# A change to a kernel

A Trainium2 kernel in raw Bass. Each change is traced through the code before it is run; then its result is given, and at the end why.

## The inputs

From the reference program:

~~~python
D_MODEL = 1024
BATCH = 1
SEQ = 256
DEPTH = 2
N_MIXERS = 2
CONV_WIDTH = 3
MLA_HEADS = 8
Q_LORA = 384
KV_LORA = 256
QK_NOPE = 128
QK_ROPE = 64
QK_HEAD = QK_NOPE + QK_ROPE
V_HEAD = 128
ROPE_THETA = 10000.0
ATTN_BLOCK = 128
PEER_HEADS = 8
PEER_KEYS = 128
PEER_EXPERTS = PEER_KEYS * PEER_KEYS
PEER_DKEY = 256
PEER_HALF = PEER_DKEY // 2
PEER_TOPK = 16
PEER_CHUNK = 128
NORM_EPS = 1e-6
kernel_name = "hybrid_shortconv_mla_peer_adaln"
_drawn_inputs = setup_inputs
def setup_inputs(seed: int = 0) -> dict:
    key = jax.random.key(seed)
    ks = jax.random.split(key, 24)
    f32 = jnp.float32
    n_conv = (DEPTH + N_MIXERS - 1) // N_MIXERS
    n_mla = DEPTH // N_MIXERS
    D = D_MODEL
    def nrm(k, shape, std):
        return jax.random.normal(k, shape, f32) * std
    def gain(k, shape):
        return 1.0 + 0.02 * jax.random.normal(k, shape, f32)
    x = jax.random.normal(ks[0], (BATCH, SEQ, D), f32)
    c = jax.random.normal(ks[1], (BATCH, D), f32)
    positions = jnp.broadcast_to(jnp.arange(SEQ, dtype=jnp.int32)[None, :], (BATCH, SEQ))
    return {
        "x": x,
        "c": c,
        "positions": positions,
        "tok_norm": gain(ks[2], (DEPTH, D)),
        "ch_norm": gain(ks[3], (DEPTH, D)),
        "ada_w": nrm(ks[4], (DEPTH, D, 6 * D), 0.5 * D ** -0.5),
        "ada_b": nrm(ks[5], (DEPTH, 6 * D), 0.02),
        "conv_in_w": nrm(ks[6], (n_conv, D, 3 * D), D ** -0.5),
        "conv_w": nrm(ks[7], (n_conv, CONV_WIDTH, D), CONV_WIDTH ** -0.5),
        "conv_out_w": nrm(ks[8], (n_conv, D, D), D ** -0.5),
        "mla_in_w": nrm(ks[9], (n_mla, D, Q_LORA + KV_LORA + QK_ROPE), D ** -0.5),
        "q_a_norm": gain(ks[10], (n_mla, Q_LORA)),
        "kv_a_norm": gain(ks[11], (n_mla, KV_LORA)),
        "q_b_w": nrm(ks[12], (n_mla, Q_LORA, MLA_HEADS * QK_HEAD), Q_LORA ** -0.5),
        "kv_b_w": nrm(ks[13], (n_mla, KV_LORA, MLA_HEADS * (QK_NOPE + V_HEAD)), KV_LORA ** -0.5),
        "q_norm": gain(ks[14], (n_mla, QK_HEAD)),
        "k_norm": gain(ks[15], (n_mla, QK_HEAD)),
        "mla_out_w": nrm(ks[16], (n_mla, MLA_HEADS * V_HEAD, D), (MLA_HEADS * V_HEAD) ** -0.5),
        "peer_q_w": nrm(ks[17], (DEPTH, D, PEER_HEADS * PEER_DKEY), D ** -0.5),
        "peer_subkeys": nrm(ks[18], (DEPTH, PEER_HEADS, 2, PEER_KEYS, PEER_HALF), PEER_HALF ** -0.5),
        "peer_u": nrm(ks[19], (DEPTH, PEER_EXPERTS, D), D ** -0.5),
        "peer_v": nrm(ks[20], (DEPTH, PEER_EXPERTS, D), 0.5),
    }
def setup_inputs(seed=0):
    import zlib
    import numpy as np
    out = dict(_drawn_inputs(seed))
    spreads = {}
    factors = {'tok_norm': 3.017,
     'ch_norm': 19.67,
     'q_a_norm': 8.0,
     'kv_a_norm': 8.0,
     'q_norm': 8.0,
     'k_norm': 8.0}
    for name, (base, spread) in spreads.items():
        noise = np.random.default_rng([zlib.crc32(name.encode()), seed]).standard_normal(out[name].shape)
        drawn = base * np.exp(spread * noise) if base else spread * noise
        out[name] = __import__('jax').numpy.asarray(drawn.astype(out[name].dtype))
    for name, factor in factors.items():
        out[name] = (out[name] * factor).astype(out[name].dtype)
    return out
~~~

## The kernel

This version passes the check below. Parts that the changes do not touch are left out, as marked.

~~~python
from contextlib import ExitStack
import numpy as np
import concourse.bass as bass
from concourse import mybir
F32 = mybir.dt.float32
F32R = mybir.dt.float32r
BF16 = mybir.dt.bfloat16
F16 = mybir.dt.float16
U32 = mybir.dt.uint32
I32 = mybir.dt.int32
ALU = mybir.AluOpType
ACT = mybir.ActivationFunctionType
AX = mybir.AxisListType
P = 128
D = 1024
KB = D // P
T = 256
TT = T // P
HEADS = 8
# ... lines 20 to 22 left out
KEYS, TOPK = 128, 16
PAIRS = 2 * HEADS
SEL = HEADS * TOPK
# ... lines 26 to 32 left out
QUART = KEYS // 4
AHEAD = QUART
GT = 16
DUP = 4
AFTER = (1, 2, 3, 5, 6, 7)
SEARCH = [p for h in range(HEADS) for p in [("q", 2 * h), ("q", 2 * h + 1)] + ([("u", AFTER.index(h))] if h in AFTER else [])]
EARLY = len(AFTER)
POOL_AHEAD = 6
# ... lines 41 to 51 stand in the diff
    n = AHEAD - EARLY - SCATTER
    return range((j - SCATTER) * FIRST // n, (j - SCATTER + 1) * FIRST // n)
QUAD = 4
CANDS = 64
CAND_ROWS = ((0, 0, 1, 16), (16, 1, 3, 8), (40, 4, 4, 4), (56, 8, 8, 1))
G_SCALE = 2.0 ** 14
NEG = -3.0e38
C_ID, C_ONE, C_MASK = 0, 128, 256
# ... lines 60 to 86 left out
PI_2 = float(np.float32(np.floor((TWO_PI - PI_1) * 2.0 ** 21) / 2.0 ** 21))
PI_3 = float(np.float32(TWO_PI - PI_1 - PI_2))
# ... lines 89 to 95 stand in the diff
        def sem(name):
            return ctx.enter_context(nc.semaphore(name))
        xT = sb("xT", [P, KB * T])
        con = sb("con", [P, C_N])
        vec = sb("vec", [P, V_N])
        eps = sb("eps", [P, 1])
        crow = sb("crow", [P, D])
# ... lines 103 to 112 left out
        arena = sb("arena", [P, 2 * QUART * T])
        ring_g = sb("ring_g", [P, AHEAD * T])
        iota = sb("iota", [P, KEYS], BF16)
        ia_t = sb("ia_t", [P, T * DUP], BF16)
        ib_t = sb("ib_t", [P, T * DUP], BF16)
        g32_t = sb("g32_t", [P, T])
# ... lines 119 to 126 left out
        zero = sb("zero", [P, P], F32R)
        ident_b = sb("ident_b", [P, P], BF16)
# ... lines 129 to 160 left out
        rot = arena[:, 11264:12288]
        sqk = arena[:, 12288:14336]
# ... lines 163 to 170 stand in the diff
        topv = arena[:, 0:TT * 2 * TOPK]
# ... lines 172 to 174 left out
        dec_f = [arena[:, 2048 + t * SEL * QUAD:2048 + (t + 1) * SEL * QUAD].bitcast(BF16) for t in range(TT)]
        keyx = arena[:, 12288:12288 + TT * SEL].bitcast(BF16)
        row_f = arena[:, 12544:12544 + TT * SEL]
        col_f = arena[:, 12800:12800 + TT * SEL]
        from_f = arena[:, 13056:13056 + TT * SEL]
# ... lines 180 to 187 stand in the diff
        best_v = arena[:, 10752:11008].rearrange("p (t n) -> p t n", t=TT)
        best_p = arena[:, 11008:11264].bitcast(U32).rearrange("p (t n) -> p t n", t=TT)
        gate = arena[:, 11264:11520].rearrange("p (t n) -> p t n", t=TT)
        dec_u = arena[:, 11520:12032].bitcast(U32).rearrange("p (x n) -> p x n", x=2)
        keys = arena[:, 8192:8192 + PAIRS * KEYS]
        yrow = arena[:, 0:TT * D]
        banks = lambda b, n: ctx.enter_context(nc.psum_tensor(f"bank{b}", [P, n * 512], F32))
# ... lines 195 to 198 left out
        STAT = ps[2]
        SC = ps[3:5]
        TR = ps[5:7]
# ... lines 202 to 207 stand in the diff
        VB = [ps[b] for b in (3, 4, 7, 1)]
# ... lines 209 to 214 left out
        ident = con[:, C_ID:C_ID + P]
# ... lines 216 to 230 left out
        ada1_landed = sem("ada1_landed")
# ... lines 232 to 242 stand in the diff
        rstd0_copied = sem("first_rstd_of_all_tokens_ready")
# ... lines 244 to 266 left out
        idx_copied = sem("chosen_experts_repeated")
# ... lines 268 to 270 left out
        gate_parts = sem("gate_parts_ready")
# ... lines 272 to 275 left out
        g_first = sem("first_parts_of_gates_copied")
# ... lines 277 to 281 left out
        w_mul = sem("weighted_gelu_ready")
# ... lines 283 to 329 left out
        def _(sp):
            def load(src, index, stage, j, unroll=0, it=0, width=D):
                slot, _, _, n = ring(stage, j, unroll, it)
                sp.wait_ge(lo_done, n)
# ... lines 334 to 337 left out
            def load_ada(n, row, slot):
                sp.wait_ge(ada_used, n + 1)
                sp.dma_start(ada[:, slot, :], ada_in[bass.ds(row, 1)].rearrange("o p n -> p (o n)")
                             ).then_inc(ada_landed[slot], 16)
            def load_experts(l):
# ... lines 343 to 345 left out
                if l == 0:
                    sp.dma_start(con[:, C_MASK:C_N], con_in[:, C_MASK:C_N]).then_inc(s_iota, 16)
                    sp.dma_start(iota_w, iota_in).then_inc(s_iota, 16)
                for j in range(AHEAD - EARLY):
                    load(u_in, k0 + EARLY + j, f"ahead{l}", j)
                def load_ada1(it, n):
                    if l == 0:
                        sp.wait_ge(ada1_used, it + (n + 1))
                        sp.dma_start(ada1[:], ada_in[bass.ds(it + (n + ADA_FIRST), 1)].rearrange("o p n -> p (o n)")
                                     ).then_inc(ada1_landed, 16)
                def mix_loads(q, it):
                    for e in range(4):
                        v = k0 + q * QUART + e
                        load(u_in, it * 4 + (v + AHEAD), f"mix{l}", 64 * q + 2 * e, 8, it)
                        load(v_in, it * 4 + v, f"mix{l}", 64 * q + 2 * e + 1, 8, it)
# ... lines 361 to 384 stand in the diff
                            load(v_in, it * 4 + (k0 + 3 * QUART + j), f"last{l}", j, 4, it)
                        load_ada1(it, 48)
                    if l == 0 and first == 0:
                        sp.wait_ge(g_done, 2 + BLOCKS)
                        sp.dma_start(posi, pos_in.partition_broadcast(P)).then_inc(s_pos, 16)
            sp.dma_start(crow[:], c_in.partition_broadcast(P)).then_inc(s_c, 16)
            load_ada(0, KB, 0)
            sp.dma_start(xT[:], xT_in).then_inc(s_const, 16)
            sp.dma_start(con[:, 0:C_MASK], con_in[:, 0:C_MASK]).then_inc(s_const, 16)
            sp.dma_start(vec[:], vec_in).then_inc(s_const, 16)
# ... lines 395 to 412 left out
            sp.dma_start(keys, key_in[0]).then_inc(s_key, 16)
# ... lines 414 to 425 left out
            sp.wait_ge(o_copied, HEADS)
            sp.dma_start(keys, key_in[1]).then_inc(s_key, 16)
            load_experts(1)
            for t in range(TT):
                for g in range(2):
                    sp.wait_ge(yt_added, 4 + 2 * t + g + 1)
                    part = lambda a: a.rearrange("p (k t) -> p k t", t=T)[:, 4 * g:4 * g + 4, t * P:(t + 1) * P]
                    sp.dma_start(part(out), part(xT[:])).then_inc(s_out, 16)
            sp.wait_ge(s_out, 64)
        @block.tensor
        def _(pe):
# ... lines 437 to 475 left out
            def conv_pair():
# ... lines 477 to 479 left out
                first, second = range(KB // 2), range(KB // 2, KB)
# ... lines 481 to 608 left out
            def peer(l):
# ... lines 610 to 629 left out
                def turn(t):
                    pe.wait_ge(dec_done, TT * l + t + 1)
                    for x in range(2):
                        chosen = eq[t].rearrange("p (n j) -> p n j", j=TOPK)[:, x * SEL:(x + 1) * SEL]
                        for j in range(TOPK):
                            pe.matmul(GB[t][:, x * P:(x + 1) * P], chosen[:, :, j], ident_b[:],
# ... lines 636 to 658 stand in the diff
                        for s in range(2):
                            j = 64 * q + 4 * s
                            wide_u_panel(l, f"mix{l}", j, 8, it, it * 4 + (96 * l + 32 * q + 2 * s + 1), PAN[0])
                            pe.wait_ge(wt_ready, it * 2 + (64 * l + 16 * q + s + 1))
                            v_panel(f"mix{l}", j + 1, 8, it, s, 0)
                            wide_u_panel(l, f"mix{l}", j + 2, 8, it, it * 4 + (96 * l + 32 * q + 2 * s + 2), PAN[1])
# ... lines 665 to 676 stand in the diff
                        pe.wait_ge(wt_ready, it * 2 + (64 * l + 48 + s + 1))
# ... lines 678 to 713 left out
            def spread_latent_rstd(n):
                pe.wait_ge(lat_rstd, n)
                for t in range(TT):
                    mm = pe.matmul(STAT[:, T + t * P:T + (t + 1) * P], rstd[:, 2 * n + t:2 * n + t + 1].broadcast_to([P, P]),
                                   ident, start=True, stop=True)
                mm.then_inc(lat_spread, 1)
            def attention():
# ... lines 721 to 725 left out
                def in_panel(j, bank):
                    product(bank[:, 0:T], wait_split("mla_in", j, 0, 0), 0, KB, 0).then_inc(pan_done, 1)
# ... lines 728 to 735 left out
                def head_panel(stage, j, bank, width, kb, acts):
                    slots = wait_split(stage, j, 0, 0)
                    product(bank[:, 0:T], slots, 0, kb, 0, acts)
                    product(bank[:, T:2 * T], slots, width, kb, 0, acts).then_inc(pan_done, 1)
# ... lines 740 to 778 left out
                def spread_key_rstd(n):
                    bank = BC[n]
# ... lines 781 to 860 left out
            pe.sem_inc(g_done, 2)
            pe.wait_ge(s_eps, 1)
            pe.sem_inc(u_summed, 2)
# ... lines 864 to 878 left out
        def _(act):
            def split_hi(stage, j, unroll=0, it=0):
# ... lines 881 to 884 left out
                nc.scalar.copy(w_hi[:, slot, 0:width], raw[:, slot, 0:width]).then_inc(hi_done, 1)
            def split_act(n, c0, width):
                act.wait_ge(f32_ready, n)
                nc.scalar.copy(act_hi[:, c0:c0 + width], lat[:, c0:c0 + width]).then_inc(act_hi_ready, 1)
# ... lines 889 to 899 left out
            def normalise(n, l, s0):
                for k in range(KB):
                    act.wait_ge(scaled, KB * (n - 1) + k + 1)
                    c = l * 48 + s0 * KB + k
                    nc.scalar.activation(act_hi[:, k * T:(k + 1) * T], act32[:, k * T:(k + 1) * T],
                                         ACT.Identity, bias=mod[:, c:c + 1]).then_inc(norm_hi, 1)
            def conv_high(k):
# ... lines 907 to 909 left out
                nc.scalar.copy(conv_act[0][k], conv_ps[k]).then_inc(conv_hi, 1)
# ... lines 911 to 917 left out
            def gelu(l, stage, j, unroll, it, bank, slot):
                act.wait_ge(pan_done, ring(stage, j, unroll, it)[3] + HI)
                nc.scalar.activation(ring_g[:, bass.ds(slot * T, T)], bank[:, 0:T], ACT.Gelu).then_inc(pan_read[l], 1)
            def copy_low(l, stage, j, unroll, it, bank, slot):
                act.wait_ge(pan_done, ring(stage, j, unroll, it)[3] + HI)
                nc.scalar.copy(ring_g[:, bass.ds(slot * T, T)], bank[:, T:2 * T]).then_inc(lo_copied, 1)
# ... lines 924 to 931 left out
            def copy_first(quarter, count, token0):
                act.wait_ge(g_done, count + 2)
                g = arena[:, quarter % 2 * QUART * T:(quarter % 2 + 1) * QUART * T].rearrange("p (a t) -> p a t", t=T)
                for n in range(2):
                    i = nc.scalar.copy(g[:, :, bass.ds(token0 + n * (GT // 2), GT // 2)],
                                       GB[n][:].rearrange("p (t x a) -> p x a t", x=2, a=QUART)[:, 0])
                i.then_inc(g_first, 1)
            def split_weighted(par, count):
# ... lines 940 to 947 stand in the diff
                warm(ACT.Gelu)
                for i, (kind, n) in enumerate(SEARCH):
                    split_hi(f"sel{l}", i + HI_LEAD)
                    if kind == "q":
                        act.wait_ge(pan_done, ring(f"sel{l}", i)[3] + HI)
                        nc.scalar.copy(q_sb[:, n % 2, :], PAN[i % 2][:, 0:T]).then_inc(pan_read[l], 1)
                    else:
                        gelu(l, f"sel{l}", i, 0, 0, PAN[i % 2], n)
                def turned(t):
# ... lines 957 to 959 left out
                    for n, to in enumerate((ia_t, ib_t)):
                        i = nc.scalar.copy(to[:, t * P * DUP:(t + 1) * P * DUP].rearrange("p (t r) -> p t r", r=DUP),
                                           GB[t][:, n * P:(n + 1) * P].unsqueeze(2).broadcast_to([P, P, DUP]))
                    i.then_inc(idx_copied, 1)
                    act.wait_ge(gate_parts, TT * l + t + 1)
                    for part, to in ((g_high, gh_t), (g_low, gl_t)):
# ... lines 966 to 982 stand in the diff
                        act.wait_ge(gate_in, l + 1)
                        nc.scalar.copy(keyx, top_i.rearrange("p t n -> p (t n)")).then_inc(keys_cast, 1)
                        nc.scalar.activation(gate, gate, ACT.Exp).then_inc(gate_exp, 1)
# ... lines 986 to 994 left out
                def split_part(part, ready, count, done):
                    act.wait_ge(ready, count)
                    nc.scalar.copy(part(wt_hi[:, 0, :]), part(w32[:])).then_inc(done, 1)
                def mix_body(q, it, end, by_matmul):
                        for s in range(2):
                            j = 64 * q + 4 * s
                            split_hi(f"mix{l}", j + HI_LEAD, 8, it)
                            copy_low(l, f"mix{l}", j, 8, it, PAN[0], it * 4 + 2 * s)
                            split_hi(f"mix{l}", j + 1 + HI_LEAD, 8, it)
                            act.wait_ge(u_summed, it * 4 + (96 * l + 32 * q + 2 * s + 3))
                            split_hi(f"mix{l}", j + 2 + HI_LEAD, 8, it)
                            gelu_sum(it * 4 + 2 * s)
                            if end and s:
                                split_part(most, w_most, 3 * l + q + 1, wt_hi_most)
                            copy_low(l, f"mix{l}", j + 2, 8, it, PAN[1], it * 4 + (2 * s + 1))
                            if by_matmul:
                                copy_first(q + 1, block_of(l, q, it, s), (it * 2 + s) * GT)
                            if end and s:
                                split_part(rest, w_mul, it * 2 + (64 * l + 16 * q + s + 2), wt_hi_ready)
                            else:
                                split_weighted(1 - s, it * 2 + (64 * l + 16 * q + s + 2))
                            act.wait_ge(u_summed, it * 4 + (96 * l + 32 * q + 2 * s + 4))
# ... lines 1017 to 1026 stand in the diff
                    for s in range(2):
                        if not (end and s and l):
# ... lines 1029 to 1036 left out
                for t in range(TT):
                    act.wait_ge(y_done, TT * l + t + 1)
                    nc.scalar.mul(yrow[:, 2 * t * 512:(2 * t + 1) * 512], YB[2 * t][:], 1.0 / G_SCALE).then_inc(y_copied[0], 1)
                    if l == 0 and t == 0:
                        split_hi(f"last{l}", 3 + HI_LEAD, 4, 7)
                if l == 0:
                    warm(ACT.Sqrt)
                    for t in range(TT):
                        for g in range(2):
# ... lines 1046 to 1051 stand in the diff
            act.wait_ge(s_const, 48)
            for t in range(TT):
# ... lines 1054 to 1058 left out
            nc.scalar.copy(rstd[:, T:2 * T], STAT[:, T:2 * T]).then_inc(rstd0_copied, 1)
# ... lines 1060 to 1062 left out
            for k in range(KB):
                act.wait_ge(by_rstd, 1 + k * 2 // KB)
                c = slice(k * T, (k + 1) * T)
                nc.scalar.activation(act32[:, c], act32[:, c], ACT.Copy, scale=gain[:, k:k + 1]).then_inc(by_gain, 1)
# ... lines 1067 to 1082 left out
            def root(sums, col, width, dims, done):
                nc.scalar.activation(rms[:, col:col + width], sums, ACT.Sqrt, bias=eps[:], scale=1.0 / dims).then_inc(done, 1)
# ... lines 1085 to 1088 left out
            def copy_keys(j):
                act.wait_ge(pan_done, ring("k_b", j)[3] + HI)
                c = slice(j * 2 * T, (j + 1) * 2 * T)
                nc.scalar.copy(kn[:, c], PAN[j % 2][:]).then_inc(evac["k_b"], 1)
# ... lines 1093 to 1106 left out
            for k in range(KVB):
                act.wait_ge(f32_ready, k + 1)
                nc.scalar.copy(kv_act[0][k], SC[k][:, 0:T]).then_inc(act_hi_ready, 1)
# ... lines 1110 to 1122 left out
            for k, count in ((0, 2), (2, 2), (1, 3)):
                act.wait_ge(f32_ready, KVB + count)
                nc.scalar.copy(norm_act[0][k], q_lat[k]).then_inc(act_hi_ready, 1)
# ... lines 1126 to 1142 left out
            for h in range(HEADS):
# ... lines 1144 to 1146 left out
                nc.scalar.activation(z, src, ACT.Copy, scale=con[:, c:c + 1]).then_inc(qz_ready, 1)
# ... lines 1148 to 1162 left out
            for i in range(HEADS + 3):
                if 2 <= i <= HEADS + 1:
                    act.wait_ge(p_tr, i - 1)
                    nc.scalar.copy(pT[:, i % 2, :], TR[i % 2][:, 0:384]).then_inc(p_copied, 1)
                if i < HEADS:
                    act.wait_ge(s_masked, i + 1)
                    for t, (c0, c1) in enumerate(((0, P), (P, 3 * P))):
                        e = nc.scalar.activation(s_sb[:, i % 3, c0:c1], s_sb[:, i % 3, c0:c1], ACT.Exp,
                                                 bias=smax[:, i % 3, t:t + 1], scale=rstd[:, 24 + 8 * t + i:25 + 8 * t + i],
                                                 accum_out=ssum[:, i % 3, t:t + 1])
                    e.then_inc(p_exp, 1)
                if i >= 3:
                    h = i - 3
                    act.wait_ge(o_done, h + 1)
                    nc.scalar.copy(act_hi[:, h * T:(h + 1) * T], (OV, STAT)[h % 2][:, 0:T]).then_inc(o_hi, 1)
# ... lines 1178 to 1180 left out
        def _(pool):
# ... lines 1182 to 1191 left out
            def select_panels(l):
                for j in range(len(SEARCH)):
# ... lines 1194 to 1200 stand in the diff
                c = slice(half * KB * T // 2, (half + 1) * KB * T // 2)
                by_block = lambda a: a.rearrange("p (k t) -> p k t", t=T)
                pool.tensor_tensor(by_block(act32[:, c]), by_block(xT[:, c]),
                                   rstd[:, T:2 * T].unsqueeze(1).broadcast_to([P, KB // 2, T]), ALU.mult).then_inc(by_rstd, 1)
            for j in range(24):
                split_lo("conv_in", j)
# ... lines 1207 to 1220 stand in the diff
            for j in range(7):
# ... lines 1222 to 1230 left out
        def _(dve):
# ... lines 1232 to 1252 left out
            def ada1_row(n, j):
                dve.wait_ge(ada1_landed, n * 16 + 16)
                dve.tensor_tensor_reduce(out=ada1[:], in0=ada1[:], in1=crow[:], scale=1.0, scalar=0.0, op0=ALU.mult,
                                         op1=ALU.add, accum_out=ada_sum[:, j:j + 1]).then_inc(ada1_used, 1)
# ... lines 1257 to 1264 left out
            def scale_x(n):
                dve.wait_ge(rstd_spread, n)
                for k in range(KB):
                    c = slice(k * T, (k + 1) * T)
                    dve.scalar_tensor_tensor(out=act32[:, c], in0=xT[:, c], scalar=gain[:, k:k + 1], in1=STAT[:, T:2 * T],
                                             op0=ALU.mult, op1=ALU.mult).then_inc(scaled, 1)
# ... lines 1271 to 1278 left out
            def add_to_x(stage, l, last_count, between=None):
                for j in range(KB):
                    wait_product(stage, j)
                    xk = xT[:, j * T:(j + 1) * T]
                    dve.scalar_tensor_tensor(out=xk, in0=PAN[j % 2][:, 0:T], scalar=mod[:, mod_col(l, 2) + j:mod_col(l, 2) + j + 1],
                                             in1=xk, op0=ALU.mult, op1=ALU.add).then_inc(evac[stage], 1)
# ... lines 1285 to 1296 left out
                dve.sem_inc(x_ready, 1)
# ... lines 1298 to 1321 left out
            def select(l):
# ... lines 1323 to 1325 left out
                def halves(h):
                    return [(SC[p][:, t * P:(t + 1) * P], tops[:, t, p, :],
                             top_i[:, t, (p * HEADS + h) * TOPK:(p * HEADS + h + 1) * TOPK],
                             work[:, (2 * p + t) * P:(2 * p + t + 1) * P]) for p in range(2) for t in tiles]
# ... lines 1330 to 1391 left out
                for t in tiles:
                    if t == 1:
                        dve.wait_ge(ranks_cast, l + 1)
                    place = dec_f[t].rearrange("p (n r) -> p n r", r=QUAD).unsqueeze(2).broadcast_to(
# ... lines 1396 to 1404 left out
                    grid = eq[t].rearrange("p (g k j) -> p g k j", g=2 * HEADS, k=TOPK)
# ... lines 1406 to 1408 left out
                    dve.sem_inc(dec_done, 1)
# ... lines 1410 to 1413 left out
            numbers = lambda a0, n: (iota[:, a0:a0 + n].rearrange("p (b r) -> p b r", r=DUP)
# ... lines 1415 to 1426 left out
            def add_gates(quarter, nth, token0):
                dve.wait_ge(g_first, nth)
                g = arena[:, quarter % 2 * QUART * T:(quarter % 2 + 1) * QUART * T].rearrange("p (a t) -> p a t", t=T)
                for n in range(2):
                    two = GB[n][:].rearrange("p (t x a) -> p x a t", x=2, a=QUART)
                    to = g[:, :, bass.ds(token0 + n * (GT // 2), GT // 2)]
                    i = dve.tensor_tensor(to, two[:, 1], to, ALU.add)
                i.then_inc(g_read, 1)
            def sum_products(nth, bank, slot):
                dve.wait_ge(lo_copied, nth)
                g = ring_g[:, bass.ds(slot * T, T)]
                dve.tensor_tensor(g, bank[:, 0:T], g, ALU.add).then_inc(u_summed, 1)
            def weigh(slot, key, count, gelus=0):
                dve.drain()
                dve.wait_ge(g_read, count)
                if gelus:
                    dve.wait_ge(u_gelu, gelus)
                dve.tensor_tensor(w32[:], ring_g[:, bass.ds(slot * T, 2 * T)], arena[:, bass.ds(key * T, 2 * T)],
                                  ALU.mult).then_inc(w_mul, 1)
# ... lines 1446 to 1456 left out
            def reduced(out_ap, shift):
# ... lines 1458 to 1463 left out
                for part, src, to in ((PI_1, ang, out_ap), (PI_2, out_ap, out_ap), (PI_3, out_ap, angle_a)):
                    dve.scalar_tensor_tensor(out=to, in0=angle_b, scalar=-part, in1=src, op0=ALU.mult, op1=ALU.add)
                    dve.drain()
                if shift:
                    dve.tensor_scalar(angle_a, angle_a, shift, None, ALU.add)
# ... lines 1469 to 1474 stand in the diff
                            dve.wait_ge(idx_copied, TT * l + g // (P // GT) + 1)
                        second_key_hots(g % 2, BLOCKS * l + g + 1, g * GT)
                        if g % (P // GT) == 0:
                            dve.wait_ge(gates_spread, TT * l + g // (P // GT) + 1)
                        first_key_hots(0, g % 2, g * GT)
# ... lines 1480 to 1489 stand in the diff
                    for s in range(2):
                        j = 64 * q + 4 * s
                        token0 = (it * 2 + s) * GT
                        split_lo(f"mix{l}", j + 1, 8, it)
                        if by_matmul:
                            second_key_hots(s, block_of(l, q, it, s), token0)
# ... lines 1496 to 1503 stand in the diff
                        split_lo(f"mix{l}", j + 3, 8, it)
                        if end and s:
                            split_part(most, wt_hi_most, 3 * l + q + 1)
# ... lines 1507 to 1517 stand in the diff
                        else:
                            split_weighted(1 - s, it * 2 + (64 * l + 16 * q + s + 2))
# ... lines 1520 to 1529 stand in the diff
                    gains(1, V_TOK + KB, 0)
                def last_body(it, end):
# ... lines 1532 to 1538 stand in the diff
                            split_weighted(1 - s, it * 2 + (64 * l + 48 + s + 2))
                        if l == 0 and s == 1 and not end:
                            ada1_row(it + 48, 0)
                            modulation(it + (ADA_FIRST + 48), 1)
                with dve.Fori(0, 7) as it:
                    last_body(it, False)
                last_body(7, True)
                for t in range(TT):
# ... lines 1547 to 1550 left out
                    dve.tensor_scalar(yrow[:, (2 * t + 1) * 512:(2 * t + 2) * 512], YB[2 * t + 1][:], 1.0 / G_SCALE, None,
                                      ALU.mult).then_inc(y_copied[1], 1)
# ... lines 1553 to 1562 left out
                dve.sem_inc(x_ready, 1)
# ... lines 1564 to 1582 left out
            def attention():
                dve.sem_inc(evac["mla_in"], 2)
# ... lines 1585 to 1593 left out
                def scale_latent(k, to):
                    dve.scalar_tensor_tensor(out=to, in0=lat[:, k * T:(k + 1) * T], scalar=vec[:, V_QA + k:V_QA + k + 1],
                                             in1=STAT[:, T:2 * T], op0=ALU.mult, op1=ALU.mult).then_inc(f32_ready, 1)
                def latent_lo(n, to, x, hi):
                    dve.wait_ge(act_hi_ready, n)
                    dve.tensor_tensor(to, x, hi.bitcast(F32), ALU.subtract).then_inc(act_ready, 1)
# ... lines 1600 to 1602 left out
                dve.sem_inc(lat_in, 1)
# ... lines 1604 to 1865 left out
~~~

## The check

Each version is built for the chip and then run in the instruction-level simulator with its race detector on. The run must end, and the outputs must be finite and agree with the reference within bounds. A version can fail by a data race, a semaphore race, a deadlock, NaN or inf, wrong values, a read of memory that it has not written, or a refusal by the build. The simulator fills memory that was never written with NaN and refuses most reads of bytes that still belong to an earlier tile.

## Change 1, to the kernel above

~~~diff
--- before.py
+++ after.py
@@ -41,11 +41,15 @@
 EXP_AFTER = 5
 TURN = (11, 13)
 SCATTER = 13
-BACK = 15
+BACK = {12: (0, 1), 15: (2,)}
 FIRST = KEYS // 8
-BLOCKS = 48
-NTH = {0: 16, 1: 24, 2: 32}
-BY_GRID = 4
+SET = 64
+SETS = 3
+BLOCKS = 40
+NTH = (12, 20, 24)
+QUARTER_READ = (16, 28, 36, 40)
+BY_GRID = (2, 4, 6)
+FETCH_FROM = (5, 6, 5)
 def block_of(l, q, it, s):
     return it * 2 + (BLOCKS * l + NTH[q] + s + 1)
 def groups_after(j):
@@ -89,7 +93,8 @@
 ROUND = 12582912.0
 def program(nc, xT_in, c_in, pos_in, vec_in, con_in, ada_in, pan_in, key_in, iota_in, u_in, v_in, out):
     ctx = ExitStack()
-    grid = [nc.dram_tensor(f"gates_by_expert{l}", (KEYS * KEYS * P, 1), F32, kind="Internal").ap() for l in range(2)]
+    grid0 = [nc.dram_tensor(f"gates_of_tile0_{l}", (KEYS * KEYS * P, 1), F32, kind="Internal").ap() for l in range(2)]
+    grid1 = [nc.dram_tensor(f"gates_of_tile1_{l}", (KEYS * KEYS * SET, 1), F32, kind="Internal").ap() for l in range(2)]
     with ctx:
         def sb(name, shape, dt=F32):
             return ctx.enter_context(nc.sbuf_tensor(name, shape, dt))
@@ -163,8 +168,8 @@
         sqkr = arena[:, 14336:14848]
         qz = arena[:, 12288:16384]
         lat = act32[:, 512:512 + 5 * T]
-        place = sb("place", [P, SEL], I32)
-        tok = sb("tok", [P, 1])
+        place = sb("place", [P, SETS * SET], I32)
+        tok = sb("tok", [P, 3])
         smax = sb("smax", [P, 3, 2])
         ssum = sb("ssum", [P, 3, 2])
         gqk = sb("gqk", [P, 1])[:]
@@ -180,8 +185,8 @@
         rank_places = lambda t, x: dec_f[t][:, x * SEL * QUAD:(x + 1) * SEL * QUAD].rearrange("p (n r) -> p n r", r=QUAD)
         iota_w = arena[:, 5120:5120 + KEYS * GT // 2].bitcast(BF16)
         eq = [arena[:, a:a + SEL * TOPK].bitcast(BF16) for a in (13312, 3584)]
-        row_start = arena[:, 12032:12032 + SEL]
-        kept = g32_t[:, 0:SEL]
+        row_start = arena[:, 12032:12032 + SETS * SET]
+        kept = g32_t[:, 0:SETS * SET]
         g_high, g_low = [arena[:, a:a + T // 2].bitcast(F16) for a in (6144, 6144 + T // 2)]
         esum = arena[:, 6656:6656 + 16]
         top_i = arena[:, 10240:10752].bitcast(U32).rearrange("p (t n) -> p t n", t=TT)
@@ -202,6 +207,7 @@
         OV = ps[7]
         YB = ps[2:6]
         GB = ps[6:8]
+        BACK_BANK = (SC[0], SC[1], STAT)
         BC = (SC[0], SC[1], STAT, SC[0], SC[1])
         angle_a, angle_b = OV[:, 0:T], OV[:, T:2 * T]
         q_lat = [ps[5][:, 0:T], ps[6][:, 0:T], ps[5][:, T:2 * T]]
@@ -232,11 +238,10 @@
         ada1_used = sem("ada1_used")
         tokens_ready = sem("token_numbers_ready")
         back_done = sem("expert_numbers_turned_back")
-        start_ready = sem("row_starts_ready")
         place_ready = sem("gate_places_ready")
         gates_kept = sem("scaled_gates_kept")
         s_zero = sem("gate_grid_zeroed")
-        added = [sem(f"gates_of_head{h}_added") for h in range(HEADS)]
+        added = [sem(f"gates_of_set{g}_added") for g in range(SETS)]
         s_grid = sem("gates_from_grid_landed")
         s_silu = sem("silu_c_ready")
         s_c = sem("c_landed")
@@ -361,24 +366,24 @@
                         if e % 2:
                             load_ada1(it * 2, 16 * q + e // 2)
                 def load_grid(quarter, n):
-                    a = quarter * QUART + 4 * n
-                    to = arena[:, (quarter % 2 * QUART + 4 * n) * T:(quarter % 2 * QUART + 4 * n + 4) * T]
-                    sp.dma_start(to.rearrange("p (a t) -> p a t", t=T)[:, :, 0:P],
-                                 grid[l][a * KEYS * P:(a + 4) * KEYS * P].rearrange("(a p t) o -> p a (t o)", p=P, t=P)
-                                 ).then_inc(s_grid, 16)
-                with sp.Fori(0, 8) as it:
-                    mix_loads(0, it)
-                for q in (1, 2):
-                    with sp.Fori(0, BY_GRID) as it:
+                    a, tokens = quarter * QUART + 4 * n, SET if quarter == 1 else P
+                    to = arena[:, (quarter % 2 * QUART + 4 * n) * T:(quarter % 2 * QUART + 4 * n + 4) * T].rearrange(
+                        "p (a t) -> p a t", t=T)
+                    by_key = lambda grid, w: grid.rearrange("(p a t) o -> p a (t o)", p=P, t=w)[:, a:a + 4]
+                    sp.dma_start(to[:, :, 0:tokens], by_key(grid0[l], P)[:, :, 0:tokens]).then_inc(s_grid, 16)
+                    if quarter == 3:
+                        sp.dma_start(to[:, :, P:P + SET], by_key(grid1[l], SET)).then_inc(s_grid, 16)
+                for q in range(3):
+                    first = FETCH_FROM[q]
+                    with sp.Fori(0, first) as it:
                         mix_loads(q, it)
-                    mix_loads(q, BY_GRID)
-                    if q == 1:
-                        sp.wait_ge(added[HEADS - 1], 16 * TOPK * (l + 1))
-                    sp.wait_ge(w_mul, 64 * l + 16 * q)
-                    for g, parts in enumerate(((0, 1, 2), (3, 4, 5), (6, 7))):
-                        for n in parts:
+                    sp.wait_ge(added[q], 16 * SET * (l + 1))
+                    if q:
+                        sp.wait_ge(w_mul, 64 * l + 16 * q)
+                    for it in range(first, 8):
+                        for n in range((it - first) * 8 // (8 - first), (it - first + 1) * 8 // (8 - first)):
                             load_grid(q + 1, n)
-                        mix_loads(q, BY_GRID + 1 + g)
+                        mix_loads(q, it)
                 for first in (0, 4):
                     with sp.Fori(first, first + 4) as it:
                         for j in range(4):
@@ -636,23 +641,31 @@
                                       start=(j == 0), stop=(j == TOPK - 1))
                     mm = pe.transpose(GB[t][:, 2 * P:3 * P], gate[:, t, :], ident)
                     mm.then_inc(idx_done, 1)
-                def turn_back():
-                    pe.wait_ge(idx_copied, TT * (l + 1))
+                def turn_back(g):
+                    pe.wait_ge(idx_copied, TT * l + g // 2 + 1)
+                    bank = BACK_BANK[g]
+                    halves = lambda a: a.rearrange("p (h e i) -> p e h i", h=HEADS, e=2)
                     for n, numbers in enumerate((ia_t, ib_t)):
-                        by_rank = numbers[:, 0:P * DUP].rearrange("p (t r) -> p t r", r=DUP)[:, :, 0]
-                        mm = pe.matmul(SC[0][:, n * P:(n + 1) * P], by_rank, ident_b[:], start=True, stop=True)
+                        by_rank = numbers[:, g * SET * DUP:(g + 1) * SET * DUP].rearrange("p (t r) -> p t r", r=DUP)[:, :, 0]
+                        for e in range(2):
+                            pe.matmul(bank[e * SET:(e + 1) * SET, n * SET:(n + 1) * SET], by_rank, halves(ident_b[:])[:, e],
+                                      start=True, stop=True)
+                    for e in range(2):
+                        mm = pe.matmul(bank[e * SET:(e + 1) * SET, 2 * SET:3 * SET], g32_t[:, g * SET:(g + 1) * SET],
+                                       halves(ident)[:, e], start=True, stop=True)
                     mm.then_inc(back_done, 1)
                 for j in range(AHEAD - EARLY):
                     if j in TURN:
                         turn(TURN.index(j))
-                    if j == BACK:
-                        turn_back()
+                    for g in BACK.get(j, ()):
+                        turn_back(g)
                     u_panel(l, f"ahead{l}", j, len(SEARCH) + 1 + j, PAN[j % 2])
                     for g in groups_after(j) if j >= SCATTER else ():
                         if g == 1:
                             pe.wait_ge(idx_copied, TT * (l + 1))
                         scatter(l, g % 2, BLOCKS * l + g + 1)
-                pe.wait_ge(place_ready, l + 1)
+                pe.wait_ge(place_ready, SETS * (l + 1))
+                pe.wait_ge(gates_kept, SETS * (l + 1))
                 for n in range(4):
                     pe.matmul(YB[n][:], zero[:], act_hi[:, 0:512], start=True, stop=False, skip_group_check=True)
                 def mix_body(q, it, by_matmul):
@@ -665,12 +678,10 @@
                             if by_matmul:
                                 scatter_side(l, s, block_of(l, q, it, s))
                             v_panel(f"mix{l}", j + 3, 8, it, s, 1)
-                with pe.Fori(0, 8) as it:
-                    mix_body(0, it, True)
-                for q in (1, 2):
-                    with pe.Fori(0, BY_GRID) as it:
+                for q in range(3):
+                    with pe.Fori(0, BY_GRID[q]) as it:
                         mix_body(q, it, False)
-                    with pe.Fori(BY_GRID, 8) as it:
+                    with pe.Fori(BY_GRID[q], 8) as it:
                         mix_body(q, it, True)
                 with pe.Fori(0, 7) as it:
                     for s in range(2):
@@ -940,8 +951,11 @@
                 act.wait_ge(w_mul, count)
                 nc.scalar.copy(wt_hi[:, par, :], w32[:]).then_inc(wt_hi_ready, 1)
             def peer(l):
-                nc.scalar.dma_start(grid[l][2 * QUART * KEYS * P:KEYS * KEYS * P].rearrange("(p c t) o -> p c (t o)", p=P, t=P),
-                                    zero[:].bitcast(F32).unsqueeze(1).broadcast_to([P, 2 * QUART, P])).then_inc(s_zero, 16)
+                zeros = zero[:].bitcast(F32).unsqueeze(1)
+                for n, grid, w, q in ((0, grid0, P, 1), (1, grid1, SET, 3)):
+                    to = grid[l].rearrange("(p n) o -> p (n o)", p=P)[:, q * QUART * w:KEYS * w]
+                    nc.scalar.dma_start(to.rearrange("p (c t) -> p c t", t=P), zeros.broadcast_to([P, (4 - q) * QUART * w // P, P])
+                                        ).then_inc(s_zero, 16)
                 rms_of(2 * l + 2)
                 act.sem_inc(pan_read[l], 2)
                 normalise(2 * l + 2, l, 3)
@@ -966,17 +980,23 @@
                         i = nc.scalar.copy(to[:, t * P * DUP:(t + 1) * P * DUP].rearrange("p (t r) -> p t r", r=DUP),
                                            part[:, t * P:(t + 1) * P].unsqueeze(2).broadcast_to([P, P, DUP]))
                     i.then_inc(gates_spread, 1)
-                def row_starts():
+                def row_starts(g):
                     act.wait_ge(tokens_ready, 1)
-                    act.wait_ge(back_done, l + 1)
-                    nc.scalar.activation(row_start, SC[0][:, P:2 * P], ACT.Identity, bias=tok[:], scale=float(P)
-                                         ).then_inc(start_ready, 1)
-                    nc.scalar.mul(kept, gate[:, 0, :], G_SCALE).then_inc(gates_kept, 1)
+                    act.wait_ge(back_done, SETS * l + g + 1)
+                    bank, c = BACK_BANK[g], slice(g * SET, (g + 1) * SET)
+                    for e in range(2):
+                        p = slice(e * SET, (e + 1) * SET)
+                        col = 1 - e + g % 2
+                        i = nc.scalar.activation(row_start[p, c], bank[p, SET:2 * SET], ACT.Identity,
+                                                 bias=tok[p, col:col + 1], scale=float(KEYS * (P if g < 2 else SET)))
+                    if g == 2:
+                        act.wait_ge(gate_parts, TT * (l + 1))
+                    nc.scalar.copy(kept[:, c], bank[:, 2 * SET:3 * SET]).then_inc(gates_kept, 1)
                 for j in range(AHEAD - EARLY):
                     if j in TURN:
                         turned(TURN.index(j))
-                    if j == BACK:
-                        row_starts()
+                    for g in BACK.get(j, ()):
+                        row_starts(g)
                     split_hi(f"ahead{l}", j + HI_LEAD)
                     gelu(l, f"ahead{l}", j, 0, 0, PAN[j % 2], EARLY + j)
                     if j == EXP_AFTER:
@@ -1017,10 +1037,9 @@
                             split_hi(f"mix{l}", j + 3 + HI_LEAD, 8, it)
                             gelu_sum(it * 4 + (2 * s + 1))
                 for q in range(3):
-                    if q:
-                        with act.Fori(0, BY_GRID) as it:
-                            mix_body(q, it, False, False)
-                    with act.Fori(BY_GRID if q else 0, 7) as it:
+                    with act.Fori(0, BY_GRID[q]) as it:
+                        mix_body(q, it, False, False)
+                    with act.Fori(BY_GRID[q], 7) as it:
                         mix_body(q, it, False, True)
                     mix_body(q, 7, True, True)
                 def last_body(it, end):
@@ -1046,6 +1065,7 @@
                             act.wait_ge(yt_added, 2 * t + g + 1)
                             squares(t, g)
             act.sem_inc(g_read, 2)
+            act.sem_inc(g_first, FIRST)
             act.wait_ge(s_c, 16)
             nc.scalar.activation(silu_c, crow[:], ACT.Silu).then_inc(s_silu, 1)
             nc.scalar.activation(crow[:], crow[:], ACT.Silu).then_inc(s_silu, 1)
@@ -1194,7 +1214,7 @@
                     split_lo(f"sel{l}", j)
                 for j in range(POOL_AHEAD):
                     split_lo(f"ahead{l}", j)
-            pool.iota(tok[:], [[P, 1]], 0, 1, allow_small_or_imprecise_dtypes=True).then_inc(tokens_ready, 1)
+            pool.iota(tok[:], [[SET, 3]], -SET, 1, allow_small_or_imprecise_dtypes=True).then_inc(tokens_ready, 1)
             pool.wait_ge(s_const, 48)
             pool.wait_ge(rstd0_copied, 1)
             for half in range(2):
@@ -1207,14 +1227,16 @@
             for j in range(KB):
                 split_lo("conv_out", j)
             def add_gates_by_dma(l):
-                pool.wait_ge(s_zero, 16 * (l + 1))
-                pool.wait_ge(place_ready, l + 1)
-                pool.wait_ge(gates_kept, l + 1)
-                for h in range(HEADS):
-                    for n in range(h * TOPK, (h + 1) * TOPK):
-                        pool.indirect_dma_start(grid[l], bass.IndirectOffsetOnAxis(place[:, n:n + 1], 0), kept[:, n:n + 1], None,
-                                                compute_op=ALU.add).then_inc(added[h], 16)
-                    pool.wait_ge(added[h], 16 * TOPK * (l + 1))
+                pool.wait_ge(s_zero, 32 * (l + 1))
+                for g in range(SETS):
+                    grid = (grid0, grid0, grid1)[g][l]
+                    pool.wait_ge(place_ready, SETS * l + g + 1)
+                    pool.wait_ge(gates_kept, SETS * l + g + 1)
+                    for h in range(HEADS):
+                        for n in range(g * SET + h * TOPK // 2, g * SET + (h + 1) * TOPK // 2):
+                            pool.indirect_dma_start(grid, bass.IndirectOffsetOnAxis(place[:, n:n + 1], 0), kept[:, n:n + 1], None,
+                                                    compute_op=ALU.add).then_inc(added[g], 16)
+                        pool.wait_ge(added[g], 16 * SET * l + 16 * TOPK // 2 * (h + 1))
             select_panels(0)
             add_gates_by_dma(0)
             pool.wait_ge(lo_done, ring("last0", 31)[3] + RAW)
@@ -1469,6 +1491,13 @@
                     dve.drain()
                 return dve.tensor_scalar(out_ap, angle_a, 3.1415925, -3.1415925, ALU.min, ALU.max)
             def experts(l):
+                def places(g):
+                    dve.wait_ge(gates_kept, SETS * l + g + 1)
+                    bank, c = BACK_BANK[g], slice(g * SET, (g + 1) * SET)
+                    dve.scalar_tensor_tensor(out=place[:, c], in0=bank[:, 0:SET], scalar=float(P if g < 2 else SET),
+                                             in1=row_start[:, c], op0=ALU.mult, op1=ALU.add).then_inc(place_ready, 1)
+                for g in BACK[12]:
+                    places(g)
                 for j in range(SCATTER, AHEAD - EARLY):
                     for g in groups_after(j):
                         if g % (P // GT) == 0:
@@ -1480,10 +1509,8 @@
                     split_lo(*((f"ahead{l}", j + 1) if j + 1 < AHEAD - EARLY else (f"mix{l}", 0)))
                     if j == SCATTER:
                         gate_part(l, 1)
-                    if j == BACK:
-                        dve.wait_ge(start_ready, l + 1)
-                        dve.scalar_tensor_tensor(out=place[:], in0=SC[0][:, 0:P], scalar=float(KEYS * P), in1=row_start,
-                                                 op0=ALU.mult, op1=ALU.add).then_inc(place_ready, 1)
+                    for g in BACK.get(j, ()):
+                        places(g)
                 weigh(0, 0, BLOCKS * l + 16 + 2)
                 split_weighted(0, 64 * l + 1)
                 def mix_body(q, it, end, by_matmul):
@@ -1496,8 +1523,7 @@
                         split_lo(f"mix{l}", j + 2, 8, it)
                         sum_products(it * 4 + (96 * l + 32 * q + 2 * s + 1), PAN[0], it * 4 + 2 * s)
                         if end and s:
-                            if q:
-                                dve.wait_ge(s_grid, 16 * 8 * (2 * l + q))
+                            dve.wait_ge(s_grid, 16 * (32 * l + 8 * (q + 1) + (8 if q == 2 else 0)))
                             weigh_part(most, (q + 1) % 2 * QUART, w_most)
                         if by_matmul:
                             first_key_hots(q + 1, s, token0)
@@ -1507,11 +1533,11 @@
                         if l == 0:
                             ada1_row(it * 2 + (16 * q + s), s)
                         if not (end and s):
-                            weigh(it * 4 + (2 * s + 2), it * 4 + (q % 2 * QUART + 2 * s + 2), BLOCKS * l + (16, 32, 40)[q] + 2)
+                            weigh(it * 4 + (2 * s + 2), it * 4 + (q % 2 * QUART + 2 * s + 2), BLOCKS * l + QUARTER_READ[q] + 2)
                         split_lo(f"mix{l}", j + 4, 8, it)
                         sum_products(it * 4 + (96 * l + 32 * q + 2 * s + 2), PAN[1], it * 4 + (2 * s + 1))
                         if by_matmul:
-                            add_gates(q + 1, it * 2 + (32 * l + NTH[q] - 16 + s + 1), token0)
+                            add_gates(q + 1, it * 2 + (24 * l + NTH[q] + s + 1), token0)
                         if end and s:
                             weigh_part(rest, (q + 1) % 2 * QUART, w_mul)
                             split_part(rest, wt_hi_ready, it * 2 + (64 * l + 16 * q + s + 2)).then_inc(wt_ready, 1)
@@ -1520,10 +1546,9 @@
                     if l == 0:
                         modulation(it * 2 + (ADA_FIRST + 16 * q), 2)
                 for q in range(3):
-                    if q:
-                        with dve.Fori(0, BY_GRID) as it:
-                            mix_body(q, it, False, False)
-                    with dve.Fori(BY_GRID if q else 0, 7) as it:
+                    with dve.Fori(0, BY_GRID[q]) as it:
+                        mix_body(q, it, False, False)
+                    with dve.Fori(BY_GRID[q], 7) as it:
                         mix_body(q, it, False, True)
                     mix_body(q, 7, True, True)
                 if l == 0:
@@ -1532,7 +1557,7 @@
                     for s in range(2):
                         split_lo(f"last{l}", 2 * s + 1, 4, it)
                         if not (end and s):
-                            weigh(it * 4 + (2 * s + 2), it * 4 + (QUART + 2 * s + 2), BLOCKS * l + 48 + 2)
+                            weigh(it * 4 + (2 * s + 2), it * 4 + (QUART + 2 * s + 2), BLOCKS * l + QUARTER_READ[3] + 2)
                         if not (end and s):
                             split_lo(f"last{l}", 2 * s + 2, 4, it)
                         if not (end and s):
~~~

### Trace

1. The diff in order.
 - Constants: `BLOCKS` 40, `NTH`, `QUARTER_READ`, `BY_GRID`, `FETCH_FROM` and a dict `BACK`.
 - DRAM: `grid0` and `grid1`.
 - Buffers: `place` [P,192], `tok` [P,3], `row_start` and `kept` 192 wide, `BACK_BANK`.
 - Semaphores: `start_ready` removed; `added` is per set.
 - SP: `load_grid` and its loops.
 - PE: `turn_back(g)`, the waits before `YB`, the loops.
 - ACT: zeroing, `row_starts(g)`, the loops, `sem_inc(g_first, FIRST)`.
 - Pool: `iota` and `add_gates_by_dma`.
 - DVE: `places(g)`, the `s_grid`, `g_read` and `g_first` counts, the loops.

2. Block numbers, from `it * 2 + (BLOCKS * l + NTH[q] + s + 1)`.
 - q=0, it=2, s=0 gives 17; it=7, s=1 gives 28.
 - q=1 starts at it=4 with 29 and ends at 36.
 - q=2 starts at it=6 with 37 and ends at 40.
 The first 16 blocks come from `groups_after`, so the run is unbroken, and layer 1 begins at 57. `QUARTER_READ` 16, 28, 36, 40 matches the ends.

3. Does `g_first` agree? `add_gates` waits for `it*2 + 24l + NTH[q] + s + 1`, which is 17 at the first block. ACT adds 16 at the start and `copy_first` adds one, making 17. Layer 0 ends at 16+24 = 40 and layer 1 asks for 41 first. The counts meet exactly.

4. Token coverage, at 16 tokens per block.
 - Quarter 1: matmul from token 64, `grid0` gives 0:64.
 - Quarter 2: matmul from 128, `grid0` gives 0:128.
 - Quarter 3: matmul from 192, `grid0` gives 0:128 and `grid1` gives 128:192.
 No token is missed or written twice.

5. Addresses. `row_start` is ib·KEYS·w plus token, and `place` adds ia·w. The reader splits `(p a t)` with p = second key and a = first key, so they agree. `tok[p,c]` = p + 64(c−1). Set 0: e=0 uses column 1 (p), e=1 uses column 0 (p−64). Set 1: columns 2 and 1 give p+64 and p, which is 64+(p−64). Set 2 repeats set 0, for its own grid. The largest value is below 2^21, exact in fp32.

6. Can one indirect DMA hold a repeated index? The Trainium skill's DMA page says duplicates within one accumulating DMA lose additions. Column h·8+i carries, in partitions e·64+token, rank h·16+8e+i. The two halves share a token and head but have different ranks, hence different chosen experts. `halves` splits (h e i) as 8·2·8, consistent with this. Between heads Pool waits for 1024l + 128(h+1): eight DMAs of 16, ending at 1024 = 16·SET. No duplicate survives.

7. Gates. `kept` now comes through `g32_t` by an identity matmul. `turn_back` waits for `idx_copied` of its tile. The write of `g32_t` sits in left-out lines, so its scale and exact place cannot be confirmed; `turned` fits. Overwriting: `kept` of sets 0 and 1 is written after `back_done` (PE has read it) and after `turned(0)` waited for that tile's `gate_parts`. Set 2 waits for `gate_parts` of both tiles. The write-after-read orders hold.

8. PSUM. Each set uses its own bank: SC[0], SC[1], STAT, columns 0:192, partitions 0:64 and 64:128. Every matmul there is a complete group. ACT reads after `back_done`, and DVE after `gates_kept`, which follows ACT's reads on a strict FIFO engine. Therefore ACT and DVE do not meet in one bank. `YB` includes STAT and SC; PE waits for `place_ready` and `gates_kept` at 3(l+1) before its zero matmuls. Earlier DVE reads of scores precede `dec_done`, which `turn` awaited.

9. Deadlock at j=12? PE does `turn(0)` and panel 11, then `turn_back(0)` and `(1)`. ACT does `turned(0)`, gelu 11, then `row_starts`. DVE waits in `places(0)` before its loop. In the loop it splits `ahead` j+1 from 14 on, so low parts up to 13 are outside this wait. At j=15 `places(2)` comes after the split of 16, while PE and ACT need nothing from it until the mix. No cycle forms.

10. Arena overlap. `row_start` spans 12032:12224, below `keyx` at 12288. Quarter 1 occupies 8192:16384, so its loads and `copy_first` overwrite `row_start` and `eq[0]`. SP first loads five iterations of panels, whose `lo_done` waits follow DVE's `places(2)`; ACT's copy waits for a block whose hots DVE makes after `places(2)`. Both are ordered.

11. SP reuse of slots. Quarter 2 overwrites slot 0 after `w_mul` ≥ 64l+16, quarter 3 slot 1 after 64l+32. `s_grid`: 8, 8 and 16 DMAs per layer; DVE asks for 8, 16, 32 plus 32l. Could quarter 2's increments meet the first wait? They come after six iterations of q=1 loads, which need splits beyond that wait. Ranges for three iterations are 0:2, 2:5, 5:8; for two, 0:4, 4:8. SP issues the last parts before the loads of it=7, so DVE cannot starve.

12. Zeroing. `grid0` clears columns from quarter 1, 96·128; `grid1` clears 6144:8192 = 16·128. Two DMAs make 32 per layer, matching `s_zero`. Quarters left unzeroed receive additions but are never loaded; the old kernel left two quarters so as well.

13. SP reads `grid0` for quarter 1 after `added[0]` alone, while Pool may be adding set 1 to the same tensor. Is this a race? The read takes tokens 0:64 of each row; set 1 adds to tokens 64:128. By byte they are disjoint. A detector that took an indirect destination as the whole tensor would object, yet the sixteen unordered additions per head in the passing code would already have met it. `added[1]` and `added[2]` guard the wider reads.

14. Shapes: a [P,8,8] moving operand against a [64,64] output has equal counts, and partition 64 is a legal column start. `place` grows 256 bytes and `tok` 8, small.

15. Forecast: no fault is found. The riskiest access is the quarter 1 load beside set 1's additions, closed by `[:, :, 0:tokens]` with `tokens` = SET and by `sp.wait_ge(added[q], 16 * SET * (l + 1))`. The residual doubt is the builder's view of the new matmuls and the unseen writer of `g32_t`. A pass is expected.

Verdict before the run: it passes the check (chance of passing: 77 in 100).

### Result

The version passed the check. It also gave the right result on a Trainium2 chip.

## Why change 1 passed

A near version failed with a data race:

~~~text
PsumBankConflict: PSUM bank conflict (core 0): DVE READ(bank3) and the earlier Activation READ(bank3) both use PSUM bank 3, partitions 0-31, and nothing orders them: the earlier instruction is Activation instruction #168 and engine DVE is only synchronized with Activation instructions through #167.
Prior Instruction I-10869 : ACT TensorCopy out=[dt.float32@g32_t_set:[[256, 128], [1, 64]]] in=[dt.float32@bank3_set+128:[[512, 128], [1, 64]]]  update:S[scaled_gates_kept]++1
[cut]
~~~

From that version to this one:

~~~diff
--- before.py
+++ after.py
@@ -239,5 +239,4 @@
         tokens_ready = sem("token_numbers_ready")
         back_done = sem("expert_numbers_turned_back")
-        start_ready = sem("row_starts_ready")
         place_ready = sem("gate_places_ready")
         gates_kept = sem("scaled_gates_kept")
@@ -991,5 +990,4 @@
                         i = nc.scalar.activation(row_start[p, c], bank[p, SET:2 * SET], ACT.Identity,
                                                  bias=tok[p, col:col + 1], scale=float(KEYS * (P if g < 2 else SET)))
-                    i.then_inc(start_ready, 1)
                     if g == 2:
                         act.wait_ge(gate_parts, TT * (l + 1))
@@ -1495,5 +1493,5 @@
             def experts(l):
                 def places(g):
-                    dve.wait_ge(start_ready, SETS * l + g + 1)
+                    dve.wait_ge(gates_kept, SETS * l + g + 1)
                     bank, c = BACK_BANK[g], slice(g * SET, (g + 1) * SET)
                     dve.scalar_tensor_tensor(out=place[:, c], in0=bank[:, 0:SET], scalar=float(P if g < 2 else SET),
~~~

The riskiest place is the hand-over of one bank from ACT to DVE. For each set, `row_starts(g)` reads `BACK_BANK[g]` three times: two `nc.scalar.activation` reads of `bank[p, SET:2 * SET]`, then `nc.scalar.copy(kept[:, c], bank[:, 2 * SET:3 * SET])`. `places(g)` on DVE then reads `bank[:, 0:SET]`.

The columns differ but the bank and partitions are the same. The Trainium skill's PSUM page counts read against read as a collision there.

`dve.wait_ge(gates_kept, SETS * l + g + 1)` keeps this right, because `gates_kept` is incremented by the copy, the last of ACT's reads.

The near version waited on `start_ready`, incremented by the second activation. Its message names that copy: output `g32_t_set` 64 wide, input `bank3_set+128`, which is `2 * SET`, updating `scaled_gates_kept`. DVE was synchronized with ACT only through #167, and the copy is #168. Bank 3 is `SC[0]`, so set 0. The message's printed part does not show the DVE instruction; it is likely the `scalar_tensor_tensor` of `places`.

The rule comes from the message and from the PSUM page.

The trace in hindsight. The forecast was right. Step 8 decided it: "DVE after `gates_kept`, which follows ACT's reads" is exactly the order that the near version lacked, though step 15 ranked another access as riskiest.

Step 2 is false in "layer 1 begins at 57": its first block is 40 + 0 + 1 = 41, from `scatter(l, g % 2, BLOCKS * l + g + 1)`; 57 = 40 + 12 + 4 + 1 is its first block inside the mix.

Steps 7 (writer of `g32_t`), 8 (score reads before `dec_done`), 9 (low parts up to 13) and 10 and 11 (`lo_done` counts) rested on left-out lines. The result settles the doubts over the checker's view of indirect additions in step 13, the new matmuls, and the scale in `g32_t`.

To carry over. When a change makes two engines read different columns of one PSUM bank in the same 32-partition quadrant, check that the second engine's wait covers the first engine's last access to that bank, and not only the access that makes the needed data.
